# A change to a kernel

A Trainium2 kernel in raw Bass. Each change is traced through the code before it is run; then its result is given, and at the end why.

## The inputs

From the reference program:

~~~python
D_MODEL = 2048
BATCH = 1
SEQ = 256
DEPTH = 1
M_HEADS = 4
M_HEAD_DIM = 256
M_WIDTH = M_HEADS * M_HEAD_DIM
M_CHUNK = 64
M_CONV = 4
A_HEADS = 8
A_HEAD_DIM = 128
A_WIDTH = A_HEADS * A_HEAD_DIM
MOBA_BLOCK = 256
MOBA_TOPK = 3
Q_CHUNK = 16
REL_BUCKETS = 32
REL_MAX_DIST = 128
N_GROUPS = 4
EXP_PER_GROUP = 8
N_EXPERTS = N_GROUPS * EXP_PER_GROUP
TOP_K_IN_GROUP = 2
D_FF_EXPERT = 256
N_BRANCH = 2
RMS_EPS = 1e-6
LN_EPS = 1e-5
IN_COLS = 4 * M_WIDTH + 2 * M_HEADS + 3 * A_WIDTH + N_BRANCH * D_MODEL
kernel_name = 'hybrid_mlstm_moba_hmoe'
_drawn_inputs = setup_inputs
def setup_inputs(seed: int = 0) -> dict:
    key = jax.random.key(seed)
    ks = jax.random.split(key, 20)
    f32 = jnp.float32
    def nrm(k, shape, scale):
        return jax.random.normal(k, shape, f32) * scale
    i_bias = nrm(ks[4], (DEPTH, M_HEADS), 0.1)
    f_bias = jnp.linspace(3.0, 6.0, M_HEADS, dtype=f32)[None, :] + nrm(ks[5], (DEPTH, M_HEADS), 0.1)
    return {
        'x': nrm(ks[0], (BATCH, SEQ, D_MODEL), 1.0),
        'norm1_g': 1.0 + nrm(ks[1], (DEPTH, D_MODEL), 0.02),
        'w_in': nrm(ks[2], (DEPTH, D_MODEL, IN_COLS), D_MODEL ** -0.5),
        'conv_w': nrm(ks[3], (DEPTH, M_CONV, 2 * M_WIDTH), M_CONV ** -0.5),
        'if_bias': jnp.concatenate([i_bias, f_bias], axis=-1),
        'mnorm_g': 1.0 + nrm(ks[6], (DEPTH, M_WIDTH), 0.02),
        'w_branch_m': nrm(ks[7], (DEPTH, M_WIDTH, D_MODEL), M_WIDTH ** -0.5),
        'w_branch_a': nrm(ks[8], (DEPTH, A_WIDTH, D_MODEL), A_WIDTH ** -0.5),
        'w_out': nrm(ks[9], (DEPTH, D_MODEL, D_MODEL), D_MODEL ** -0.5),
        'rel_bias': nrm(ks[10], (REL_BUCKETS, A_HEADS), 0.5),
        'norm2_g': 1.0 + nrm(ks[11], (DEPTH, D_MODEL), 0.02),
        'w_grp': nrm(ks[12], (DEPTH, D_MODEL, N_GROUPS), D_MODEL ** -0.5),
        'b_grp': nrm(ks[13], (DEPTH, N_GROUPS), 0.01),
        'w_exp': nrm(ks[14], (DEPTH, D_MODEL, N_EXPERTS), D_MODEL ** -0.5),
        'b_exp': nrm(ks[15], (DEPTH, N_EXPERTS), 0.01),
        'w1': nrm(ks[16], (DEPTH, N_EXPERTS, D_MODEL, D_FF_EXPERT), D_MODEL ** -0.5),
        'w3': nrm(ks[17], (DEPTH, N_EXPERTS, D_MODEL, D_FF_EXPERT), D_MODEL ** -0.5),
        'w2': nrm(ks[18], (DEPTH, N_EXPERTS, D_FF_EXPERT, D_MODEL), D_FF_EXPERT ** -0.5),
        'final_g': 1.0 + nrm(ks[19], (D_MODEL,), 0.02),
    }
def setup_inputs(seed=0):
    import zlib
    import numpy as np
    out = dict(_drawn_inputs(seed))
    spreads = {}
    factors = {'mnorm_g': 3.285, 'b_grp': 4.928, 'b_exp': 11.581, 'final_g': 8.509, 'norm2_g': 2.76}
    for name, (base, spread) in spreads.items():
        noise = np.random.default_rng([zlib.crc32(name.encode()), seed]).standard_normal(out[name].shape)
        drawn = base * np.exp(spread * noise) if base else spread * noise
        out[name] = __import__('jax').numpy.asarray(drawn.astype(out[name].dtype))
    for name, factor in factors.items():
        out[name] = (out[name] * factor).astype(out[name].dtype)
    return out
~~~

## The kernel

This version passes the check below. Parts that the changes do not touch are left out, as marked.

~~~python
from contextlib import ExitStack, contextmanager
import numpy as np
import concourse.bass as bass
from concourse import mybir
F32 = mybir.dt.float32
F32R = mybir.dt.float32r
I32 = mybir.dt.int32
ALU = mybir.AluOpType
ACT = mybir.ActivationFunctionType
AX = mybir.AxisListType
ds = bass.ds
P = 128
T = 256
TT = T // P
D = 2048
DC = D // P
M_HEADS, M_DIM = 4, 256
M_WIDTH = M_HEADS * M_DIM
# ... lines 19 to 21 left out
BUCKETS, MAX_DIST = 32, 128
GROUPS, PER_GROUP = 4, 8
EXPERTS = GROUPS * PER_GROUP
# ... lines 25 to 27 left out
MASKED = -1e30
# ... lines 29 to 33 left out
UNIT = 256
HALF_K = DC // 2
# ... lines 36 to 42 stand in the diff
UNITS_VO = 2 * M_WIDTH // UNIT
UNITS_VA = A_WIDTH // UNIT
UNITS_GATES = 2 * D // UNIT
UNITS_BRANCH = D // UNIT
UNITS_OUT = D // UNIT
UNIT_QKA = UNITS_QK
UNIT_VO = UNIT_QKA + UNITS_QKA
# ... lines 50 to 53 left out
UNITS = UNIT_OUT + UNITS_OUT
HALVES = 2 * UNITS
SLOTS = 64
PAIRS = 2 * T
CHUNKS = T // SLOTS
GROUPS_OUT = TT * D // 512
N_PAIRS = EXPERTS // 2
# ... lines 61 to 68 left out
    half = BUCKETS // 2
# ... lines 70 to 73 left out
def first_unit(i, u):
    return isinstance(i, int) and i == 0 and u == 0
# ... lines 76 to 79 left out
        self.eng, self.sem, self.n, self.loops = eng, sem, 0, []
    def done(self, ins):
        ins.then_inc(self.sem, 1)
        self.n += 1
        value = self.n
        for i, per in self.loops:
            value = i * per + value
        self.eng.wait_ge(self.sem, value)
# ... lines 88 to 97 left out
def layer(nc, x, norm1_g, w_in, conv_w, if_bias, mnorm_g, w_branch_m, w_branch_a, w_out, rel_bias,
          norm2_g, w_grp, b_grp, w_exp, b_exp, w1, w3, w2, final_g, onehot, out):
    ctx = ExitStack()
    with ctx:
        place = {"at": 2048, "end": 229 * 1000}
        def sb(name, shape, dt=F32, at=None):
            size = int(np.prod(shape[1:])) * 4
            where = place["at"] if at is None else at
            if at is None:
                place["at"] += (size + 31) // 32 * 32
            assert where + size <= place["end"], (name, where + size)
            return nc.alloc_sbuf_tensor_at(name, shape, dt, offset=where)
        def sem(name):
            return ctx.enter_context(nc.semaphore(name))
        KB = 1024
        AT_TOK = place["at"]
        AT_ACT = AT_TOK + 24 * KB
        AT_WRAW = AT_ACT + 32 * KB
        AT_WSPLIT = AT_WRAW + 32 * KB
        AT_GATES = AT_WSPLIT + 32 * KB
        AT_QK = AT_GATES + 32 * KB
# ... lines 119 to 123 left out
        wsplit = sb("wsplit", [P, 2, HALF_K, 2, UNIT], F32R, at=AT_WSPLIT)
        gates = sb("gates", [P, 2 * DC, T], at=AT_GATES)
        xin = sb("xin", [P, TT, D], at=AT_GATES)
# ... lines 127 to 132 stand in the diff
        w2s = [[sb("w2_a0", [P, FC, D], at=AT_QK + 16 * KB), sb("w2_b0", [P, FC, D], at=AT_WRAW + 32 * KB)],
               [sb("w2_a1", [P, FC, D], at=AT_W2), sb("w2_b1", [P, FC, D], at=AT_WRAW + 48 * KB)]]
        x2lo = sb("x2lo", [P, TT, D], F32R, at=AT_QK)
        x2hi = sb("x2hi", [P, TT, D], F32R, at=AT_TOK)
# ... lines 137 to 139 left out
        ident = sb("ident", [P, P])
# ... lines 141 to 143 left out
        before = sb("before", [P, P])
# ... lines 145 to 150 left out
        AT_PHASE = place["at"]
        pick = sb("pick", [M_HEADS, M_HEADS, P])
# ... lines 153 to 155 left out
        lsg = sb("lsg", [P, TT, M_HEADS])
# ... lines 157 to 163 stand in the diff
        mean_var = sb("mean_var", [P, TT, 2])
        expm = sb("expm", [P, TT, M_HEADS])
# ... lines 166 to 176 stand in the diff
        wif = sb("wif", [P, DC, 2, 2 * M_HEADS], F32R, at=AT_EARLY + 1024)
# ... lines 178 to 186 left out
        osum = sb("osum", [P, TT, UNIT], at=AT_CONV + 8 * KB)
        sqs = sb("sqs", [P, TT, UNIT], at=AT_CONV + 10 * KB)
        x2u = sb("x2u", [P, 2, TT, UNIT], at=AT_CONV + 12 * KB)
        x2T = sb("x2T", [P, 2, 2, T], at=AT_CONV + 16 * KB)
        xsq = sb("xsq", [P, TT, D], at=AT_QK)
        place["at"] = AT_PHASE
        wrt = sb("wrt", [P, DC, 64], at=AT_CONV)
        iota_s = sb("iota_s", [P, PAIRS], at=AT_PHASE)
        fold_r = sb("fold_r", [P, GROUPS + EXPERTS], at=AT_CONV + 6400)
        lgT = sb("lgT", [P, T], at=AT_CONV + 6656)
        place["at"] = AT_PHASE + 2 * KB + 256
        brt = sb("brt", [P, GROUPS + EXPERTS])
        sq2 = sb("sq2", [P, TT, UNITS_OUT])
        lr = sb("lr", [P, TT, GROUPS + EXPERTS])
        iota_e = sb("iota_e", [P, EXPERTS])
        AT_HID = place["at"]
        place["at"] += 2 * KB
        iota_c = sb("iota_c", [P, CHUNKS, SLOTS])
        assert place["at"] - 3 * KB - 256 < AT_CONV, "what is written while w_out streams"
        rt = sb("rt", [P, 5, TT, EXPERTS])
# ... lines 207 to 212 stand in the diff
        AT_ONES_R = place["at"]
# ... lines 214 to 242 left out
        hidT = sb("hidT", [P, FC, P], at=AT_HID)
# ... lines 244 to 249 stand in the diff
        raw_loaded = [sem(f"raw_loaded{i}") for i in range(RAW)]
        rounded, split, used, acc_free = sem("rounded"), sem("split"), sem("used"), sem("acc_free")
        dve_s, pool_s = sem("dve_step"), sem("pool_step")
        squares, normed, turned, hi_ready, bank_free, first_rounded = (sem(n) for n in (
# ... lines 254 to 256 left out
        rev_summed, rev_ready, rev_stored, flip_loaded = (sem(n) for n in (
            "rev_summed", "rev_ready", "rev_stored", "bias_loaded"))
        conv_ready, conv_sig, first_tap, silu_done = (sem(n) for n in (
            "conv_ready", "conv_sigmoid", "first_tap", "silu_done"))
# ... lines 261 to 268 stand in the diff
            "logits_summed", "scores_summed", "decay_arg", "decay_exp"))
        negmax, prob_exp, prob_ready, scored_ready = (sem(n) for n in (
# ... lines 271 to 276 left out
        x2_loaded, x2_ready, moe_par, iotas = (sem(n) for n in (
            "x2_loaded", "x2_ready", "expert_params_loaded", "iotas_ready"))
        squares2, x2_turned, x2T_ready, routed, wrt_ready = (sem(n) for n in (
            "squares2", "x2_turned", "x2T_ready", "router_summed", "router_weights_ready"))
        x2hi_ready, x2lo_ready = sem("x2hi_ready"), sem("x2lo_ready")
        lg_summed, lg_ready = sem("logits_by_expert_summed"), sem("logits_by_expert_copied")
        gexp_go, gexp_done, mk_ready, rank_summed, sel_ready, xg_summed, xg_act, xg_dve, tab_ready = (
# ... lines 284 to 286 left out
        w13_loaded = [[sem(f"{w}_loaded_{h}") for h in ("first", "second")] for w in ("w1", "w3")]
        w2_loaded = [sem(f"w2_loaded{slot}") for slot in range(2)]
        w2_last = [sem(f"w2_last_piece{n}_loaded") for n in range(4)]
        w2_fourteenth = [sem(f"w2_pair14_piece{n}_loaded") for n in range(4)]
# ... lines 291 to 297 stand in the diff
        mix_ready, mix_turned, slots_ready, scattered, added, ys_rounded = (sem(n) for n in (
            "mix_ready", "mix_turned", "slots_ready", "scattered", "added", "ye_rounded"))
        fing_loaded, squares3, squares_total, out_stored, x2g_ready = (sem(n) for n in (
# ... lines 301 to 308 left out
        x_v = x.rearrange("(t p) d -> p t d", p=P)
# ... lines 310 to 321 left out
        LAST = N_PAIRS - 1
# ... lines 323 to 328 left out
        def all_evicted(eng, end):
# ... lines 330 to 335 stand in the diff
            with eng.If(most < SLOTS + 1):
# ... lines 337 to 341 left out
        def passes(eng, chunks, steps=None, per=0):
# ... lines 343 to 352 left out
        def _(sp):
# ... lines 354 to 359 left out
            def pair(col, half):
                for q in range(PAIR_HALVES):
                    load(q, win_v[:, q % 2, :, ds(col + (q // 2) * UNIT, UNIT)],
                         None if half is None else half + q)
# ... lines 364 to 383 left out
            with sp.Fori(0, UNITS_BRANCH // 2) as i:
                for q in range(PAIR_HALVES):
# ... lines 386 to 395 stand in the diff
            def load_part(b, e, part):
                w, h = divmod(part, 2)
# ... lines 398 to 549 left out
        def _(act):
# ... lines 551 to 563 left out
            def round_ahead(u, unit, i, last=False):
                for q in (2 * u + 2, 2 * u + 3):
                    round_half(q, i * 16 + (16 * (unit // 2 + q // RAW) + 16),
                               i * PAIR_HALVES + (2 * unit + q))
# ... lines 568 to 606 left out
            for u in range(2):
                round_ahead(u, UNIT_QKA, 0)
            act.wait_ge(absf_ready, 1)
# ... lines 610 to 619 stand in the diff
                round_ahead(u % 2, UNIT_VA, u // 2)
            round_one(UNIT_VA, 4, UNITS_VA // 2 - 1)
            act.wait_ge(mt_ready, 1)
            act.activation(expm[:], expm[:], ACT.Exp, scale=-1.0).then_inc(expm_ready, 1)
# ... lines 624 to 670 left out
            act.dma_start(brt[:, 0:GROUPS], b_grp.partition_broadcast(P)).then_inc(moe_par, 16)
            act.dma_start(brt[:, GROUPS:], b_exp.partition_broadcast(P)).then_inc(moe_par, 16)
            def x2T_copy(u, n):
                act.wait_ge(x2_turned, n + 1)
# ... lines 675 to 691 stand in the diff
# ... lines 692 to 729 left out
            def ys_round(s, n, end):
                act.wait_ge(y_summed, s * 4 + (end + 1))
                act.activation(ys_hi[:, n * 512:end * 512], ps[:, 2 + n:2 + end].rearrange("p a n -> p (a n)"),
# ... lines 733 to 739 stand in the diff
# ... lines 740 to 768 left out
        def _(pe):
# ... lines 770 to 802 left out
            def act_of(q, k):
                return act_split[:, (q % 2) * HALF_K + k]
# ... lines 805 to 833 left out
            def stage_pair(kind, unit, i):
                for q in range(PAIR_HALVES):
                    half(kind, q, i * PAIR_HALVES + (2 * unit + q), i * 2 + (unit + q // 2))
            def stage(kind, unit, start, units):
                with pe.Fori(start, units // 2) as i:
                    stage_pair(kind, unit, i)
# ... lines 840 to 865 left out
# ... lines 866 to 882 stand in the diff
                last = pe.transpose(ps[0:M_HEADS, 7, t * P:(t + 1) * P], negM[:, t], ident[:])
            last.then_inc(negM_turned, 1)
# ... lines 885 to 953 left out
            def turn_x2(u, n):
                pe.wait_ge(x2_ready, n + 2)
                for c in range(2):
                    for t in range(TT):
                        last = pe.transpose(ps[:, u, c * T + t * P:c * T + (t + 1) * P],
                                            x2u[:, u, t, c * P:(c + 1) * P], ident[:])
                last.then_inc(x2_turned, 1)
            def route(i, u):
                pe.wait_ge(x2T_ready, i * 2 + (u + 1))
# ... lines 963 to 975 stand in the diff
# ... lines 976 to 985 left out
# ... lines 986 to 998 stand in the diff
            chosen = mk[:].rearrange("p t e -> p (t e)")
            pe.matmul(ps[:, 1, TT * EXPERTS:2 * TT * EXPERTS], ones_r[:], chosen, start=True, stop=True)
            pe.matmul(ps[:, 1, 0:TT * EXPERTS], before_r[:], chosen, start=True, stop=True).then_inc(rank_summed, 1)
# ... lines 1002 to 1005 left out
            for n in range(WARM_SELECT):
# ... lines 1007 to 1013 stand in the diff
# ... lines 1014 to 1093 left out
            def experts(chunks):
                if chunks > 1:
                    def pair_in_chunks(i, load_no, slot, pieces=None):
                        with pe.Fori(0, chunks) as c:
                            s = i * chunks + c
                            hidden(i, s, xe)
# ... lines 1100 to 1105 stand in the diff
                        pair_in_chunks(j * 2 + 2, j + 1, 0)
                    pair_in_chunks(LAST - 2, N_PAIRS // 2 - 2, 1)
                    pair_in_chunks(LAST - 1, None, 0, w2_fourteenth)
                    pair_in_chunks(LAST, None, 1, w2_last)
# ... lines 1110 to 1115 stand in the diff
                                      for groups in ((0, 1), (2, 3), (), (4, 5))])
# ... lines 1117 to 1144 left out
        def _(dve):
# ... lines 1146 to 1261 left out
            def token_unit(unit, i, u, start):
                split_one(unit, 2 * u + 2, i)
                dve.wait_ge(used, i * PAIR_HALVES + (2 * unit + 2 * u + 2))
                sum_halves([tok_f[:, ds(start + (t * M_WIDTH + u * UNIT), UNIT)] for t in range(TT)],
                           [ps[:, 2 * u + t] for t in range(TT)])
                split_one(unit, 2 * u + 3, i)
# ... lines 1268 to 1284 stand in the diff
                dve.tensor_reduce(negM[:, 1, 2 * n:2 * n + 2], prob[:, :, P:T], AX.X, ALU.max)
                steps.done(dve.tensor_reduce(stat[:, 50:52], rows[:, :, 0:P], AX.X, ALU.max))
                steps.done(dve.tensor_tensor(negM[:, 1, 2 * n:2 * n + 2], negM[:, 1, 2 * n:2 * n + 2], stat[:, 50:52], ALU.max))
            dve.tensor_scalar(negM[:], negM[:], 0.0, -1.0, ALU.max, ALU.mult).then_inc(negM_ready, 1)
# ... lines 1289 to 1416 left out
            n_r = GROUPS + EXPERTS
            def router_weights():
# ... lines 1419 to 1422 left out
                dve.wait_ge(y_ready, UNITS_BRANCH + 1)
# ... lines 1424 to 1430 stand in the diff
                    dve.wait_ge(used, 2 * UNIT_OUT + u + 3)
# ... lines 1432 to 1449 stand in the diff
                    if isinstance(i, int):
                        split_one(UNIT_OUT, 2 * u + 3, i)
# ... lines 1452 to 1455 left out
                    else:
# ... lines 1457 to 1497 stand in the diff
                last = dve.scalar_tensor_tensor(lr[:, t], ps[:, 3, t * 64:t * 64 + n_r], stat[:, 22 + t:23 + t], brt[:],
                                                ALU.mult, ALU.add)
# ... lines 1500 to 1521 stand in the diff
# ... lines 1522 to 1566 left out
            def starts_of(i, c, places=((0, 0), (1, 0), (0, 1), (1, 1))):
                return [dve.value_load(starts_i[0:1, t:t + 1, ds(i * 2 + b, 1), ds(c, 1)], min_val=0, max_val=PAIRS)
                        for t, b in places]
            def keep_of(i, c):
                for b in range(2):
                    last = dve.tensor_scalar(keep[:, b], iota_c[:, ds(c, 1)].rearrange("p c s -> p (c s)"),
                                             totals[:, 0, ds(i * 2 + b, 1)], None, ALU.is_lt)
                return last
            def kept(b, n):
# ... lines 1576 to 1586 stand in the diff
                    dve.tensor_copy(xe[b][:], xg[:, :, ds(starts_at[2 * b + 1], SLOTS)])
                    dve.drain()
                    steps_x.done(dve.copy_predicated(xe[b][:], kept(b, DC), spare_slots))
                    dve.sem_inc(xe_ready, 1)
            def first_tokens(starts_at, half):
                first_second, second_first, second_second = starts_at
                ks = slice(half * (DC // 2), (half + 1) * (DC // 2))
# ... lines 1594 to 1653 left out
            def final_squares(groups):
                for g in groups:
# ... lines 1656 to 1658 left out
                    dve.scalar_tensor_tensor(fin[:, t, cols], x2[:, t, cols], 1.0, x2[:, t, cols], ALU.mult, ALU.mult,
                                             accum_out=sq2[:, t, n:n + 1]).then_inc(squares3, 1)
            def experts(chunks):
                steps_x.n, steps.n = 0, routing_steps
                if chunks > 1:
# ... lines 1664 to 1667 left out
# ... lines 1668 to 1674 stand in the diff
# ... lines 1675 to 1677 left out
                    dve.wait_ge(added, N_PAIRS * chunks * GROUPS_OUT + 1)
# ... lines 1679 to 1688 left out
# ... lines 1689 to 1711 stand in the diff
# ... lines 1712 to 1752 left out
~~~

## The check

Each version is built for the chip and then run in the instruction-level simulator with its race detector on. The run must end, and the outputs must be finite and agree with the reference within bounds. A version can fail by a data race, a semaphore race, a deadlock, NaN or inf, wrong values, a read of memory that it has not written, or a refusal by the build. The simulator fills memory that was never written with NaN and refuses most reads of bytes that still belong to an earlier tile.

## Change 1, to the kernel above

~~~diff
--- before.py
+++ after.py
@@ -36,7 +36,7 @@
 RAW = 4
 PAIR_HALVES = 4
 WARM = 12
-WARM_ROUTE, WARM_SELECT = 18, 6
+WARM_ROUTE, WARM_SELECT = 11, 3
 HALF_LEAD, NO_LEAD = 5, 8
 UNITS_QK = 2 * M_WIDTH // UNIT
 UNITS_QKA = 2 * A_WIDTH // UNIT
@@ -127,6 +127,7 @@
         qk = sb("qk", [P, 32, T], at=AT_QK)
         br_split = sb("br_split", [P, DC, 2, T], F32R, at=AT_QK)
         x2 = sb("x2", [P, TT, D], at=AT_TOK)
+        x_unit = sb("x_unit", [P, 4, TT, UNIT], at=AT_TOK + 16 * KB)
         xg = sb("xg", [P, DC, PAIRS + SLOTS], at=AT_TOK + 16 * KB)
         w13 = [sb("w13_a", [P, 2, DC, FF], at=AT_GATES), sb("w13_b", [P, 2, DC, FF], at=AT_WRAW)]
         AT_W2 = (place["end"] - 16 * KB) // 32 * 32
@@ -157,7 +158,7 @@
         lst = sb("lst", [P, TT, M_HEADS])
         cum = sb("cum", [P, TT, M_HEADS])
         aa = sb("aa", [P, TT, M_HEADS])
-        aaT = negMT = sb("row_by_head", [M_HEADS, T])
+        negMT = sb("row_by_head", [M_HEADS, T])
         negM = sb("negM", [P, TT, M_HEADS])
         pick_now = sb("pick_now", [M_HEADS, P])
         bn = sb("bn", [P, TT, 6])
@@ -166,11 +167,14 @@
         AT_CONV = place["at"]
         bias_at = sb("bias_at", [P, A_HEADS, T])
         qk_now = sb("qk_now", [P, 8, T])
+        AT_VA_NOW = place["at"]
         va_now = sb("va_now", [P, TT, 2 * A_DIM])
         vm_now = sb("vm_now", [P, TT, M_DIM + 1])
         decay = scored = sb("decay", [P, REV])
         prob = probT = sb("prob", [P, 2, REV])
+        AT_HM = place["at"]
         hm = sb("hm", [P, TT, M_DIM])
+        aa_rows = [sb("aa_rows_01", [P, 2, T], at=AT_VA_NOW), sb("aa_rows_23", [P, 2, T], at=AT_HM)]
         AT_EARLY = AT_CONV + 20 * KB
         param_rows = sb("param_rows", [PARAM_ROWS, P], at=AT_EARLY)
         wif_raw = sb("wif_raw", [P, DC, 2 * M_HEADS], at=AT_EARLY + 512)
@@ -207,6 +211,9 @@
         sc = sb("sc", [P, 12, TT])
         table = sb("table", [P, TT, EXPERTS])
         oh = sb("oh", [P, TT, 2, EXPERTS])
+        top = sb("top", [P, TT, 8], at=AT_HID)
+        place_of_top = sb("place_of_top", [P, TT, 8], mybir.dt.uint32, at=AT_HID + 64)
+        choice = sb("choice", [P, TT, 2], at=AT_HID + 128)
         mk = sb("mk", [P, TT, EXPERTS], F32R)
         wt = sb("wt", [P, TT, EXPERTS])
         rank = sb("rank", [P, TT, EXPERTS])
@@ -244,6 +251,7 @@
         hid = sb("hid", [P, FC * P], at=AT_HID + KB)
         ps = ctx.enter_context(nc.psum_tensor("ps", [P, 8, 512], F32))
         rev_dram = nc.dram_tensor("rev_dram", (A_HEADS, REV), F32, kind="Internal").ap()
+        aa_dram = nc.dram_tensor("aa_dram", (M_HEADS, T), F32, kind="Internal").ap()
         x_loaded = [sem("x_loaded_0"), sem("x_loaded_1")]
         par_loaded, late_loaded = sem("par_loaded"), sem("late_params_loaded")
         ident_ready, consts = sem("ident_ready"), sem("consts_ready")
@@ -261,8 +269,8 @@
         if_products, if_copied, if_summed, absf_ready, expf_ready, onef_ready, lnf_ready, ls_ready, cum_summed, aa_ready = (
  sem(n) for n in ("if_products", "if_copied", "if_summed", "absf_ready", "expf_ready", "onef_ready", "lnf_ready",
                              "ls_ready", "cum_summed", "aa_ready"))
-        aa_turned, aaT_ready, aa_spread, negM_ready, negM_turned, negMT_ready, mt_ready, expm_ready = (
-            sem(n) for n in ("aa_turned", "aaT_ready", "aa_spread", "negM_ready", "negM_turned",
+        aa_stored, aa_loaded, negM_ready, negM_turned, negMT_ready, mt_ready, expm_ready = (
+            sem(n) for n in ("aa_stored", "aa_rows_loaded", "negM_ready", "negM_turned",
                              "negMT_ready", "mt_ready", "expm_ready"))
         o_ready, staged = sem("o_sigmoid_ready"), sem("staged")
         logits, scores, decay_arg, decay_exp = (sem(n) for n in (
@@ -291,7 +299,9 @@
         xe_ready, h_parts, sg_ready, hid_ready, hid_turned, hidT_ready, y_summed, ys_ready = (
             sem(n) for n in ("xe_ready", "hidden_parts", "hidden_sigmoid", "hid_ready", "hid_turned",
                              "hidT_ready", "ye_summed", "ye_ready"))
-        first_quarter = sem("first_quarter_of_w1_used")
+        first_quarter, x2_summed = sem("first_quarter_of_w1_used"), sem("x2_summed")
+        tile_summed, tile_added, tile_turned, tile_copied = (sem(n) for n in (
+            "last_unit_first_tile_summed", "last_unit_first_tile_added", "last_unit_tile_turned", "last_unit_tile_copied"))
         rms_diag_ready, rms_summed, rank_read, x2_whole, x2_final, sel_first, w3_last = (sem(n) for n in (
             "rms_diag_ready", "rms_row_summed", "ranks_and_rms_row_read", "x2_whole", "x2_final", "first_choice_marked",
             "w3_last_quarter_loaded"))
@@ -330,6 +340,12 @@
             on_dve = sum(d < end for d in DVE_GATHERED)
             eng.wait_ge(xg_act, end - on_dve)
             eng.wait_ge(xg_dve, on_dve)
+        def as_chunks(unit):
+            return unit.rearrange("p t (q c) -> p t c q", c=DC)
+        def by_unit(part, n):
+            return part[:].rearrange("p t (c q) -> p t c q", c=DC)[:, :, :, ds(n * (UNIT // DC), UNIT // DC)]
+        def residual(i, u):
+            return x_unit[:, ds((i % 2) * 2 + u, 1)].rearrange("p a t n -> p (a t) n")
         def by_most(eng, experts):
             eng.wait_ge(tab_ready, 1)
             most = eng.value_load(most_i[0:1, 0:1], min_val=0, max_val=T)
@@ -386,10 +402,16 @@
                     load(q, (wbm_v, wba_v)[q % 2][:, :, ds(i * (2 * UNIT) + (q // 2) * UNIT, UNIT)],
                          i * PAIR_HALVES + 2 * UNIT_BRANCH + q)
             sp.wait_ge(br_lo, M_HEADS + 1)
-            sp.dma_start(x2[:], x_v).then_inc(x2_loaded, 16)
+            for n in range(4):
+                sp.dma_start(x_unit[:, n], x_v[:, :, n * UNIT:(n + 1) * UNIT]).then_inc(x2_loaded, 16)
             for q in range(PAIR_HALVES):
                 load(q, wout_v[:, q // 2, :, (q % 2) * UNIT:(q % 2 + 1) * UNIT], 2 * UNIT_OUT + q)
-            with sp.Fori(1, UNITS_OUT // 2) as i:
+            for i in range(1, UNITS_OUT // 2):
+                if i >= 2:
+                    sp.wait_ge(x2_ready, 2 * i - 1)
+                    for u in range(2):
+                        n = 2 * i + u
+                        sp.dma_start(x_unit[:, n % 4], x_v[:, :, n * UNIT:(n + 1) * UNIT]).then_inc(x2_loaded, 16)
                 for q in range(PAIR_HALVES):
                     load(q, wout_v[:, q % 2, :, ds(i * (2 * UNIT) + (q // 2) * UNIT, UNIT)],
                          i * PAIR_HALVES + 2 * UNIT_OUT + q)
@@ -610,10 +632,23 @@
             act.activation(lsg[:], lsg[:], ACT.Exp, scale=-1.0).then_inc(expf_ready, 1)
             act.wait_ge(onef_ready, 1)
             act.activation(lsg[:], lsg[:], ACT.Ln).then_inc(lnf_ready, 1)
-            for unit, start, units in ((UNIT_QKA, 1, UNITS_QKA), (UNIT_VO, 0, UNITS_VO)):
-                with act.Fori(start, units // 2) as i:
+            def round_stage(unit, start, end):
+                with act.Fori(start, end) as i:
                     for u in range(2):
                         round_ahead(u, unit, i)
+            round_stage(UNIT_QKA, 1, UNITS_QKA // 2)
+            for u in range(2):
+                round_ahead(u, UNIT_VO, 0)
+            act.wait_ge(aa_ready, 1)
+            for t in range(TT):
+                act.dma_start(bass.AP(tensor=aa_dram.tensor, offset=t * P, ap=[[1, P], [T, M_HEADS]]),
+                              aa[:, t], allow_slow_non_contiguous=True).then_inc(aa_stored, 16)
+            round_stage(UNIT_VO, 1, UNITS_VO // 2 - 1)
+            act.wait_ge(aa_stored, 16 * TT)
+            for n in range(2):
+                act.dma_start(aa_rows[n][:].rearrange("p h t -> p (h t)"),
+                              bass.AP(tensor=aa_dram.tensor, offset=2 * n * T, ap=[[0, P], [1, 2 * T]])).then_inc(aa_loaded, 16)
+            round_stage(UNIT_VO, UNITS_VO // 2 - 1, UNITS_VO // 2)
             act.wait_ge(acc_free, UNIT_VA)
             act.activation(tok[:, 1], tok[:, 1], ACT.Sigmoid).then_inc(o_ready, 1)
             for u in range(UNITS_VA - 1):
@@ -675,17 +710,20 @@
                 act.activation(x2T[:, u], ps[:, u], ACT.Copy).then_inc(x2T_ready, 1)
             def out_unit(i, u, end=False):
                 n = i * 2 + u
-                cols = ds(i * (2 * UNIT) + u * UNIT, UNIT)
                 if not (end and u == 1):
                     round_one(UNIT_OUT, 2 * u + 3, i)
                 if not first_unit(i, u):
                     x2T_copy(1 - u, n - 1)
                 if not end:
                     round_one(UNIT_OUT, 2 * u + 4, i)
+                if end and u == 1:
+                    for t in range(TT):
+                        act.wait_ge(tile_turned, t + 1)
+                        act.activation(x2T[:, u, :, t * P:(t + 1) * P],
+                                       ps[:, u].rearrange("p (c t) -> p c t", c=2)[:, :, t * P:(t + 1) * P],
+                                       ACT.Copy).then_inc(tile_copied, 1)
                 act.wait_ge(x2_ready, n + 2)
-                if end and u == 1:
-                    x2T_copy(u, n)
-                act.activation(x2hi[:, :, cols], x2u[:, u], ACT.Copy).then_inc(x2hi_ready, 1)
+                act.activation(by_unit(x2hi, n), as_chunks(x2u[:, u]), ACT.Copy).then_inc(x2hi_ready, 1)
                 if end and u == 1:
                     return
                 if not first_unit(i, u):
@@ -733,7 +771,10 @@
                                ACT.Copy).then_inc(ys_rounded, 1)
             def experts(chunks):
                 act.activation(spare[:], ident[:, 0:1], ACT.Sigmoid)
-                act.wait_ge(x2_whole, TT)
+                for t in range(TT):
+                    act.wait_ge(x2_summed, 4 * t + 4)
+                    for n in range(4):
+                        act.activation(x2[:, t, n * 512:(n + 1) * 512], ps[:, 4 + n], ACT.Copy).then_inc(x2_whole, 1)
                 with act.Fori(0, N_PAIRS if chunks > 1 else LAST) as i:
                     with passes(act, chunks) as c:
                         s = i * chunks + c
@@ -866,17 +907,7 @@
             pe.matmul(ps[:, 5, 0:4], upto[:], lst[:, 0], start=True, stop=True)
             pe.matmul(ps[:, 5, 4:8], ones[:], lst[:, 0], start=True, stop=False)
             pe.matmul(ps[:, 5, 4:8], upto[:], lst[:, 1], start=False, stop=True).then_inc(cum_summed, 1)
-            stage(token_half, UNIT_VO, 0, UNITS_VO - 2)
-            pe.wait_ge(aa_ready, 1)
-            for t in range(TT):
-                last = pe.transpose(ps[0:M_HEADS, 6, t * P:(t + 1) * P], aa[:, t], ident[:])
-            last.then_inc(aa_turned, 1)
-            stage_pair(token_half, UNIT_VO, UNITS_VO // 2 - 1)
-            pe.wait_ge(aaT_ready, 1)
-            for h in range(M_HEADS):
-                last = pe.matmul(ps[:, 4 + h // 2, (h % 2) * T:(h % 2 + 1) * T], pick[:, h], aaT[:],
-                                 start=True, stop=True)
-            last.then_inc(aa_spread, 1)
+            stage(token_half, UNIT_VO, 0, UNITS_VO)
             stage(token_half, UNIT_VA, 0, UNITS_VA)
             pe.wait_ge(negM_ready, 1)
             for t in range(TT):
@@ -963,13 +994,52 @@
                 for c in range(2):
                     last = pe.matmul(ps[c * 64:(c + 1) * 64, 2, 0:T],
                                      wrt[:, ds(i * 4 + (2 * u + c), 1)].rearrange("p c n -> p (c n)"), x2T[:, u, c],
-                                     start=first_unit(i, u), stop=i == UNITS_OUT // 2 - 1 and u == 1)
+                                     start=first_unit(i, u), stop=i == UNITS_OUT // 2 - 1 and u == 0)
                 return last
+            def last_half():
+                q = PAIR_HALVES - 1
+                pe.wait_ge(split, HALVES)
+                w = wsplit[:, q % 2]
+                def tile(t, ks):
+                    for k in ks:
+                        a, bank = act_of(q, k), ps[:, 6 + t, 0:UNIT]
+                        hi, lo = (a[:, part, t * P:(t + 1) * P] for part in range(2))
+                        pe.matmul(bank, hi, w[:, k, 0], start=False, stop=False)
+                        pe.matmul(bank, hi, w[:, k, 1], start=False, stop=False)
+                        last = pe.matmul(bank, lo, w[:, k, 0], start=False, stop=k == HALF_K - 1)
+                    return last
+                def turn_tile(t):
+                    for c in range(2):
+                        last = pe.transpose(ps[:, 1, c * T + t * P:c * T + (t + 1) * P],
+                                            x2u[:, 1, t, c * P:(c + 1) * P], ident[:])
+                    last.then_inc(tile_turned, 1)
+                def logits_of(t):
+                    to = ps[:, 3, t * 64:t * 64 + n_r]
+                    pe.matmul(to, lgT[:, t * P:(t + 1) * P], fold_r[:], start=True, stop=False)
+                    pe.wait_ge(tile_copied, t + 1)
+                    for c in range(2):
+                        last = pe.matmul(to, x2T[:, 1, c, t * P:(t + 1) * P], wrt[:, DC - 2 + c, 0:n_r], start=False, stop=c == 1)
+                    return last
+                tile(0, range(HALF_K)).then_inc(tile_summed, 1)
+                turn_x2(0, UNITS_OUT - 2)
+                tile(1, range(HALF_K // 2))
+                route(UNITS_OUT // 2 - 1, 0).then_inc(lg_summed, 1)
+                pe.wait_ge(tile_added, 1)
+                turn_tile(0)
+                tile(1, range(HALF_K // 2, HALF_K)).then_inc(used, 1)
+                pe.wait_ge(lg_ready, 1)
+                logits_of(0)
+                pe.wait_ge(x2_ready, UNITS_OUT + 1)
+                turn_tile(1)
+                logits_of(1).then_inc(routed, 1)
             def out_pair(i, end=False):
                 for u in range(2):
                     kind = token_half_in_place if end and u == 1 else token_half
                     half(kind, 2 * u, i * PAIR_HALVES + (2 * UNIT_OUT + 2 * u), i * 2 + (UNIT_OUT + u), bank=4)
                     route(i - 1, u)
+                    if end and u == 1:
+                        last_half()
+                        continue
                     half(kind, 2 * u + 1, i * PAIR_HALVES + (2 * UNIT_OUT + 2 * u + 1), None, bank=4)
                     turn_x2(1 - u, i * 2 + (u - 1))
             pe.wait_ge(acc_free, UNIT_OUT - 1)
@@ -986,13 +1056,6 @@
             with pe.Fori(2, UNITS_OUT // 2 - 1) as i:
                 out_pair(i)
             out_pair(UNITS_OUT // 2 - 1, end=True)
-            turn_x2(1, UNITS_OUT - 1)
-            route(UNITS_OUT // 2 - 1, 0)
-            route(UNITS_OUT // 2 - 1, 1).then_inc(lg_summed, 1)
-            pe.wait_ge(lg_ready, 1)
-            for t in range(TT):
-                last = pe.matmul(ps[:, 3, t * 64:t * 64 + n_r], lgT[:, t * P:(t + 1) * P], fold_r[:], start=True, stop=True)
-            last.then_inc(routed, 1)
             for n in range(WARM_ROUTE):
                 pe.matmul(ps[:, 6, 0:P], ident[:], ident[:], start=True, stop=True)
             pe.wait_ge(mk_ready, 1)
@@ -1007,7 +1070,7 @@
                 pe.matmul(ps[:, 6, 0:P], ident[:], ident[:], start=True, stop=True)
             pe.wait_ge(sel_ready, 1)
             pe.wait_ge(x2lo_ready, UNITS_OUT)
-            parts = [part[:].rearrange("p t (q c) -> p t c q", c=DC) for part in (x2hi, x2lo)]
+            parts = [part[:].rearrange("p t (c q) -> p t c q", c=DC) for part in (x2hi, x2lo)]
             def gather(c, t):
                 for k, part in enumerate(parts):
                     last = pe.matmul(ps[:, gather_bank(c), t * T:(t + 1) * T], part[:, t, c], sel[:, t], start=k == 0,
@@ -1100,6 +1163,7 @@
                             turn(s)
                             rows(load_no, s, slot, pieces=pieces)
                             scatter(s, 0, range(GROUPS_OUT))
+                    pe.wait_ge(x2_whole, 4 * TT)
                     pair_in_chunks(0, 0, 0)
                     with pe.Fori(0, N_PAIRS // 2 - 2) as j:
                         pair_in_chunks(j * 2 + 1, j, 1)
@@ -1110,6 +1174,7 @@
                     return
                 hidden(0, 0, (xg[:, :, PAIRS:], xe_first))
                 turn(0)
+                pe.wait_ge(x2_whole, 4 * TT)
                 rows(0, 0, 0)
                 def hidden_and_scatter(i, half):
                     hidden(i, i, xe, [[lambda groups=groups: scatter(i - 1, half, groups)]
@@ -1268,17 +1333,14 @@
             def vo_pair(i):
                 for u in range(2):
                     token_unit(UNIT_VO, i, u, (i // 2) * (TT * M_WIDTH) + (i % 2) * (2 * UNIT))
-            with dve.Fori(0, UNITS_VO // 2 - 1) as i:
+            with dve.Fori(0, UNITS_VO // 2) as i:
                 vo_pair(i)
-            dve.wait_ge(aa_turned, 1)
-            dve.tensor_copy(aaT[:], ps[0:M_HEADS, 6, 0:T]).then_inc(aaT_ready, 1)
-            vo_pair(UNITS_VO // 2 - 1)
             token_unit(UNIT_VA, 0, 0, 2 * TT * M_WIDTH)
-            dve.wait_ge(aa_spread, 1)
+            dve.wait_ge(aa_loaded, 16 * 2)
             mask_2 = mask_ts[:].unsqueeze(1).to_broadcast([P, 2, P])
             for n in range(2):
                 token_unit(UNIT_VA, n, 1 - n, n * 2 * UNIT + 2 * TT * M_WIDTH)
-                rows = ps[:, 4 + n].rearrange("p (h s) -> p h s", h=2)
+                rows = aa_rows[n]
                 dve.tensor_tensor(prob[:, :, 0:P], rows[:, :, 0:P], mask_2, ALU.add)
                 steps.done(dve.tensor_tensor(prob[:, :, P:T], rows[:, :, P:T], mask_2, ALU.add))
                 dve.tensor_reduce(negM[:, 0, 2 * n:2 * n + 2], prob[:, :, 0:P], AX.X, ALU.max)
@@ -1424,7 +1486,6 @@
                 dve.tensor_tensor(fold_r[:], ident[:, 0:n_r], ident[:, 64:64 + n_r], ALU.add)
                 dve.tensor_copy(ones_r[:], ones[:])
                 dve.tensor_copy(before_r[:], before[:])
-            dve.wait_ge(x2_loaded, 16)
             def out_sums(i, u, then_split=None):
                 n = i * 2 + u
                 if isinstance(i, int) and i == 0:
@@ -1432,18 +1493,17 @@
                 else:
                     dve.wait_ge(used, i * PAIR_HALVES + (2 * UNIT_OUT + 2 * u + 2))
                 dve.wait_ge(x2_ready, n + 1)
+                dve.wait_ge(x2_loaded, 64 if isinstance(i, int) and i == 0 else i * 32 + 32)
                 sum_halves([osum[:, t] for t in range(TT)], [ps[:, 4 + 2 * u + t] for t in range(TT)])
                 if then_split:
                     split_one(UNIT_OUT, then_split, i)
                 dve.wait_ge(acc_free, n + (UNIT_OUT + 1))
                 if not (isinstance(i, int) and i == 0):
                     dve.wait_ge(x2T_ready, n - 1)
-                dve.tensor_tensor(x2u[:, u], x2[:, :, ds(i * (2 * UNIT) + u * UNIT, UNIT)], osum[:],
-                                  ALU.add).then_inc(x2_ready, 1)
-            def x2_split(n, u, start):
+                dve.tensor_tensor(x2u[:, u], residual(i, u), osum[:], ALU.add).then_inc(x2_ready, 1)
+            def x2_split(n, u):
                 dve.wait_ge(x2hi_ready, n + 1)
-                cols = ds(start, UNIT)
-                dve.tensor_tensor(x2lo[:, :, cols], x2u[:, u], x2hi[:, :, cols].bitcast(F32),
+                dve.tensor_tensor(by_unit(x2lo, n), as_chunks(x2u[:, u]), by_unit(x2hi, n).bitcast(F32),
                                   ALU.subtract).then_inc(x2lo_ready, 1)
             def out_pair(i):
                 for u in range(2):
@@ -1457,41 +1517,33 @@
                         out_sums(i, u, 2 * u + 3)
                         split_one(UNIT_OUT, 2 * u + 4, i)
                     if not first_unit(i, u):
-                        x2_split(i * 2 + (u - 1), 1 - u, i * (2 * UNIT) + (u - 1) * UNIT)
+                        x2_split(i * 2 + (u - 1), 1 - u)
             out_pair(0)
             with dve.Fori(1, UNITS_OUT // 2 - 1) as i:
                 out_pair(i)
             split_half(3, HALVES - 1)
             out_sums(UNITS_OUT // 2 - 1, 0)
-            x2_split(UNITS_OUT - 3, 1, D - 3 * UNIT)
+            x2_split(UNITS_OUT - 3, 1)
             dve.wait_ge(squares2, UNITS_OUT - 1)
-            x2_split(UNITS_OUT - 2, 0, D - 2 * UNIT)
+            x2_split(UNITS_OUT - 2, 0)
             dve.wait_ge(x2T_ready, UNITS_OUT - 2)
             dve.wait_ge(x2lo_ready, UNITS_OUT - 2)
+            def last_add(t, added, value):
+                dve.tensor_tensor(x2u[:, 1, t], ps[:, 6 + t, 0:UNIT], x_unit[:, 3, t], ALU.add).then_inc(added, 1)
+                dve.wait_ge(added, value)
+                return dve.scalar_tensor_tensor(sqs[:, t], x2u[:, 1, t], 1.0, x2u[:, 1, t], ALU.mult, ALU.mult,
+                                                accum_out=sq2[:, t, UNITS_OUT - 1:])
+            dve.wait_ge(tile_summed, 1)
+            last_add(0, tile_added, 1)
+            dve.wait_ge(lg_summed, 1)
+            dve.tensor_copy(lgT[:], ps[:, 2, 0:T]).then_inc(lg_ready, 1)
             dve.wait_ge(used, HALVES)
-            for t in range(TT):
-                last = dve.tensor_tensor(x2u[:, 1, t], ps[:, 6 + t, 0:UNIT], x2[:, t, D - UNIT:], ALU.add)
-            last.then_inc(x2_ready, 1)
-            dve.wait_ge(x2_ready, UNITS_OUT + 1)
-            for t in range(TT):
-                last = dve.scalar_tensor_tensor(sqs[:, t], x2u[:, 1, t], 1.0, x2u[:, 1, t], ALU.mult, ALU.mult,
-                                                accum_out=sq2[:, t, UNITS_OUT - 1:])
-            steps.done(last)
+            steps.done(last_add(1, x2_ready, UNITS_OUT + 1))
             steps.done(dve.tensor_reduce(stat[:, 20:22], sq2[:], AX.X, ALU.add))
             rms(20, 22, TT, M_HEADS + 3)
-            GMAX, GNEG, GSUM, EMAX, E2MAX, E_DIFF, E_EXP, FIRST, W_1, W_2 = range(10)
+            GMAX, GNEG, GSUM, _, _, E_DIFF, E_EXP, FIRST, W_1, W_2 = range(10)
             def by_token(row, n):
                 return sc[:, row].unsqueeze(2).to_broadcast([P, TT, n])
-            def first_of(chosen, values, top, n):
-                iota_n = iota_e[:, 0:n].unsqueeze(1).to_broadcast([P, TT, n])
-                for t in range(TT):
-                    last = dve.scalar_tensor_tensor(rt[:, 1, t, 0:n], values[:, t], sc[:, top, t:t + 1], iota_e[:, 0:n],
-                                                    ALU.is_ge, ALU.mult)
-                steps.done(last)
-                steps.done(dve.tensor_reduce(sc[:, FIRST], rt[:, 1, :, 0:n], AX.X, ALU.min))
-                steps.done(dve.tensor_tensor(chosen, iota_n, by_token(FIRST, n), ALU.is_equal))
-            dve.wait_ge(lg_summed, 1)
-            dve.tensor_copy(lgT[:], ps[:, 2, 0:T]).then_inc(lg_ready, 1)
             dve.wait_ge(routed, 1)
             dve.wait_ge(iotas, 1)
             for t in range(TT):
@@ -1500,22 +1552,33 @@
             steps.done(last)
             g_log, e_log = lr[:, :, 0:GROUPS], lr[:, :, GROUPS:]
             steps.done(dve.tensor_reduce(sc[:, GMAX], g_log, AX.X, ALU.max))
-            first_of(rt[:, 2, :, 0:GROUPS], g_log, GMAX, GROUPS)
-            steps.done(dve.tensor_scalar(rt[:, 2, :, 0:GROUPS], rt[:, 2, :, 0:GROUPS], -MASKED, MASKED, ALU.mult, ALU.add))
+            for t in range(TT):
+                last = dve.scalar_tensor_tensor(rt[:, 1, t, 0:GROUPS], g_log[:, t], sc[:, GMAX, t:t + 1], iota_e[:, 0:GROUPS],
+                                                ALU.is_ge, ALU.mult)
+            steps.done(last)
+            steps.done(dve.tensor_reduce(sc[:, FIRST], rt[:, 1, :, 0:GROUPS], AX.X, ALU.min))
+            for t in range(TT):
+                last = dve.tensor_scalar(rt[:, 2, t, 0:GROUPS], iota_e[:, 0:GROUPS], sc[:, FIRST, t:t + 1], MASKED,
+                                         ALU.not_equal, ALU.mult)
+            steps.done(last)
             for t in range(TT):
                 last = dve.tensor_tensor(rt[:, 0, t].rearrange("p (g e) -> p g e", g=GROUPS),
                                          e_log[:, t].rearrange("p (g e) -> p g e", g=GROUPS),
                                          rt[:, 2, t, 0:GROUPS].unsqueeze(2).to_broadcast([P, GROUPS, PER_GROUP]), ALU.add)
             steps.done(last)
-            steps.done(dve.tensor_reduce(sc[:, EMAX], rt[:, 0], AX.X, ALU.max))
+            for t in range(TT):
+                last = dve.max(top[:, t], rt[:, 0, t])
+            steps.done(last)
+            for t in range(TT):
+                last = dve.max_index(place_of_top[:, t], top[:, t], rt[:, 0, t])
+            steps.done(last)
+            steps.done(dve.tensor_copy(choice[:], place_of_top[:, :, 0:2]))
+            steps.done(dve.tensor_tensor(oh[:], iota_s[:, 0:EXPERTS].unsqueeze(1).unsqueeze(1).to_broadcast([P, TT, 2, EXPERTS]),
+                                         choice[:].unsqueeze(3).to_broadcast([P, TT, 2, EXPERTS]), ALU.is_equal))
+            dve.tensor_tensor(mk[:], oh[:, :, 0], oh[:, :, 1], ALU.add).then_inc(mk_ready, 1)
             dve.tensor_scalar(sc[:, GNEG], sc[:, GMAX], -1.0, None, ALU.mult).then_inc(gexp_go, 1)
-            first_of(oh[:, :, 0], rt[:, 0], EMAX, EXPERTS)
-            steps.done(dve.scalar_tensor_tensor(rt[:, 0], oh[:, :, 0], 2 * MASKED, rt[:, 0], ALU.mult, ALU.add))
-            steps.done(dve.tensor_reduce(sc[:, E2MAX], rt[:, 0], AX.X, ALU.max))
-            dve.tensor_tensor(sc[:, E_DIFF], sc[:, E2MAX], sc[:, EMAX], ALU.subtract).then_inc(gexp_go, 1)
-            first_of(oh[:, :, 1], rt[:, 0], E2MAX, EXPERTS)
-            dve.tensor_tensor(mk[:], oh[:, :, 0], oh[:, :, 1], ALU.add).then_inc(mk_ready, 1)
-            x2_split(UNITS_OUT - 1, 1, D - UNIT)
+            dve.tensor_tensor(sc[:, E_DIFF], top[:, :, 1], top[:, :, 0], ALU.subtract).then_inc(gexp_go, 1)
+            x2_split(UNITS_OUT - 1, 1)
             for t in range(TT):
                 last = dve.tensor_scalar(rms_diag[:, t], ident[:], stat[:, 22 + t:23 + t], None, ALU.mult)
             last.then_inc(rms_diag_ready, 1)
@@ -1576,11 +1639,15 @@
                 return keep[:, b].bitcast(I32).unsqueeze(1).to_broadcast([P, n, SLOTS])
             def make_x2():
                 for t in range(TT):
-                    dve.tensor_tensor(x2[:, t], x2hi[:, t].bitcast(F32), x2lo[:, t].bitcast(F32), ALU.add).then_inc(x2_whole, 1)
-                dve.wait_ge(x2_whole, TT)
-            def copy_tokens(starts_at, i, c, s):
+                    for n in range(4):
+                        if t > 0:
+                            dve.wait_ge(x2_whole, n + 1)
+                        hi, lo = (part[:, t].bitcast(F32).rearrange("p (c q) -> p c q", c=DC)[:, :, 32 * n:32 * n + 32]
+                                  for part in (x2hi, x2lo))
+                        dve.tensor_tensor(ps[:, 4 + n].rearrange("p (q c) -> p c q", c=DC), hi, lo, ALU.add).then_inc(x2_summed, 1)
+                dve.wait_ge(x2_whole, 4 * TT)
+            def copy_tokens(starts_at, s):
                 dve.wait_ge(h_parts, s * PARTS + 1)
-                steps_x.done(keep_of(i, c))
                 spare_slots = xg[:, :, PAIRS:]
                 for b in range(2):
                     steps_x.done(dve.tensor_copy(spare_slots, xg[:, :, ds(starts_at[2 * b], SLOTS)]))
@@ -1668,7 +1735,9 @@
                     with steps_x.loop(0, N_PAIRS, 7 * chunks) as i:
                         with steps_x.loop(0, chunks, 7) as c:
                             s = i * chunks + c
-                            copy_tokens(starts_of(i, c), i, c, s)
+                            starts_at = starts_of(i, c)
+                            steps_x.done(keep_of(i, c))
+                            copy_tokens(starts_at, s)
                             make_mix(i, c, s)
                             slots(s, 0, s * GROUPS_OUT + 1)
                             gate(s)
@@ -1689,23 +1758,29 @@
                 make_x2()
                 slots(0, 0)
                 gate(0)
+                starts_at = starts_of(1, 0)
+                steps_x.done(keep_of(1, 0))
                 up(0)
-                copy_tokens(starts_of(1, 0), 1, 0, 1)
+                copy_tokens(starts_at, 1)
                 make_mix(1, 0, 1)
-                def pair(i, half):
+                def pair(i, half, next_pair=True):
                     ys_split(i - 1)
                     slots(i, half, (i - 1) * GROUPS_OUT + 1)
                     add(i - 1, (0, 1, 2, 3))
                     gate(i)
+                    starts_at = None
+                    if next_pair:
+                        starts_at = starts_of(i + 1, 0)
+                        steps_x.done(keep_of(i + 1, 0))
                     up(i)
                     add(i - 1, (4, 5, 6, 7))
+                    return starts_at
                 with steps_x.loop(0, N_PAIRS // 2 - 1, 14) as j:
                     for n in (1, 2):
                         i = j * 2 + n
-                        pair(i, n % 2)
-                        copy_tokens(starts_of(i + 1, 0), i + 1, 0, i + 1)
+                        copy_tokens(pair(i, n % 2), i + 1)
                         make_mix(i + 1, 0, i + 1)
-                pair(LAST, 1)
+                pair(LAST, 1, next_pair=False)
                 ys_split_part(LAST * 2 + 1, 0, 1)
                 ys_split_part(LAST * 2 + 2, 1, 2)
                 tail_add((0, 1))
~~~

### Trace

1. The hunks, in order.
- Constants: `WARM_ROUTE`, `WARM_SELECT` become 11 and 3.
- `x_unit` [P,4,2,256] is 8 KiB at `AT_TOK + 16 * KB`. `aaT` goes. `aa_rows` lie at `AT_VA_NOW` and `AT_HM`. `top`, `place_of_top`, `choice` sit at `AT_HID`.
- `aa_dram`, `aa_stored` and `aa_loaded` replace the `aa` turn and spread. New: `x2_summed`, four `tile_*` semaphores.
- SP: x arrives as units on `x2_loaded`, four first, then two at i=2 and two at i=3.
- ACT: the VO rounding loop is split around the `aa` DMAs; `out_unit` copies by tile; `x2hi` is stored chunk-major; `experts` copies banks 4–7 to `x2`.
- PE: `aa` work removed, `last_half` added, gather view changed, waits on `x2_whole` of 8.
- DVE: `residual`, `x2_split`, `last_add`, top-k by `max`/`max_index`, `make_x2` through PSUM, `keep_of` moved.

2. Does `x_unit` collide with other bytes? `x2hi` is 2·2048·4 = 16 KiB from `AT_TOK`, so it ends where `x_unit` starts. `x_unit` fills 16–24 KiB, the va part of the token buffer (`start` 2·2·1024·4 bytes = 16 KiB). SP waits `br_lo` of 5 and has already issued all branch loads. The late ones reuse raw slots whose earlier halves were consumed with attention results, which points to va being dead; the exact producers are left out. `xg` shares the bytes but is filled only after routing, later than the last read of `x_unit[:, 3]`.

3. The `aa` path. ACT waits `aa_ready`, stores two DMAs, then waits `16 * TT` = 32, the full total, before the broadcast loads; DVE waits 32, again the full total. `round_ahead` covers i=0 and `round_stage` 1–2, 3 of VO, so all four trips remain. `aa_ready` needs only earlier ACT work and `cum_summed`, issued before the VO stage, so no cycle appears. Who else uses the `va_now` and `hm` bytes at that time is in left-out lines.

4. Residual slots. `residual(i,u)` is slot (i%2)·2+u: units 0–3 in slots 0–3, units 4, 5 in 0, 1, units 6, 7 in 2, 3. `x2_ready` reaches n+2 after unit n, as `turn_x2` waits `n + 2`. At i=2, `sp.wait_ge(x2_ready, 2 * i - 1)` is 3: unit 1 done, slots 0 and 1 free. At i=3 it is 5: unit 3 done, slots 2 and 3 free. The slot reuse is ordered.

5. Can the count in `x2_loaded` be met by the wrong DMAs? The first four loads give 64, and i=0 waits 64, a full total. Loads of units 4, 5 come only after `x2_ready` 3, so after that wait. Then i=2 waits `i * 32 + 32` = 96, meant for units 4 and 5.
Loads of units 6, 7 increment the same semaphore and are issued at `x2_ready` 5, after unit 3. Unit 3's add waited `x2_loaded` only to 64 (i=1: 32+32). Nothing on that path requires loads 4 and 5 to have landed. SP itself never waits on `x2_loaded`; between them it issues only weight loads, and the `x2_ready` wait concerns DVE.

6. Following that schedule: loads 4, 5 are in flight, unit 3 finishes, SP issues loads 6, 7. The semaphore holds 64 and four DMAs each owe 16. DVE's wait for 96 can be met by 6 and 7, or by partial counts of all four. DVE would then add `x_unit[:, 0]` before its bytes land. Could the common SP queue order them? The Trainium skill's DMA page says completion is not FIFO per issuing engine, and that two in-flight DMAs sharing a semaphore can meet such a wait early. So the wait at 96 is not tied to its increments. The final 128 is a full total and is sound.

7. The kernel elsewhere separates such loads: `x_loaded_0/1`, `raw_loaded{i}`, `w2_last_piece{n}`. `x2_loaded` now lacks that separation.

8. `last_half`. Tile 0 accumulates in bank 6, tile 1 in bank 7; DVE reads bank 6 after `tile_summed` while PE writes 7. `turn_tile(0)` writes bank 1 after `route(2,1)` waited `x2T_ready` 6, so ACT's copy of unit 5 is finished. `turn_tile(1)` follows `logits_of(0)`, which waits `tile_copied` 1, so ACT has left bank 1. `x2_ready` reaches 9 as both ACT and PE expect.
Bank 2 is read after `lg_summed`; `stop` now falls on unit 6. Bank 3: t=1's `start=True` clears bits after group 0 is complete, so its data survive, as the PSUM page of the Trainium skill describes. Chunks 14, 15 plus the folded `lgT` give all 16. Cycle check: tile 0, `tile_added`, `lg_summed` (needs `x2T_ready` 7, copied by ACT before it waits `tile_turned`), `lg_ready`, `routed`: acyclic.

9. Layout. d = q·16+c. `as_chunks` gives q of 16 per unit; `by_unit` places them at n·16 in each c block; gather takes block c; `make_x2` uses q from 32n for 512 columns. These agree. PSUM writes are fp32. ACT overwrites `x2[:, t]` only after all four sums of that t (`4 * t + 4`); DVE reuses bank 4+n after `x2_whole` n+1. Whether earlier readers of banks 4–7 have finished rests on left-out lines.

10. Routing. The mask is 0 for the chosen group and -1e30 otherwise. `max` gives descending values, `max_index` uint32 indices, converted by `tensor_copy`. `top` is written after `routed`, so any overlap with `wrt` is dead. `E_DIFF` is second minus first, as before; `gexp_go` keeps its order of two. `iota_s` must start at 0; its writer is left out.

11. `keep_of` moves ahead of `up(i)`, still on DVE; each pair keeps one such step, so the 7 per trip and 14 per loop hold. The last pair skips it.

12. Weighing: the printed lines close the PSUM hand-offs and layout. The open place is `x2_loaded`: the wait at 96 in trip i=2 can be met by loads of units 6 and 7, with no edge to prevent it. The race is in the synchronisation itself, so a detector should report it even where timing favours the right order. The forecast is a semaphore race; the main doubt is whether the detector takes same-queue DMA increments as ordered.

Verdict before the run: it fails with a semaphore race (chance of passing: 34 in 100).

### Result

The version passed the check. It also gave the right result on a Trainium2 chip.

## Why change 1 passed

A near version was refused by the build:

~~~text
AssertionError: matmul: the stationary operand (lhsT) lowers to [[4096, 128], [256, 8], [1, 16]], which must be a [K, M] pattern with exactly one free dimension (got 3 dims including the partition dim); slice or rearrange lhsT so its free dims merge (the compiler back end: "RHS AP can only have one free dimension")
  line 1825, in kernel: layer(nc, *args)
  line 804, in layer: @block.tensor
  line 1078, in _: gather(c, t)
  line 1071, in gather: last = pe.matmul(ps[:, gather_bank(c), t * T:(t + 1) * T], part[:, t, c], sel[:, t], start=k == 0,
~~~

From that version to this one (the hunks that bear on the fault; 7 others are left out):

~~~diff
--- before.py
+++ after.py
@@ -128,4 +128,5 @@
         br_split = sb("br_split", [P, DC, 2, T], F32R, at=AT_QK)
         x2 = sb("x2", [P, TT, D], at=AT_TOK)
+        x_unit = sb("x_unit", [P, 4, TT, UNIT], at=AT_TOK + 16 * KB)
         xg = sb("xg", [P, DC, PAIRS + SLOTS], at=AT_TOK + 16 * KB)
         w13 = [sb("w13_a", [P, 2, DC, FF], at=AT_GATES), sb("w13_b", [P, 2, DC, FF], at=AT_WRAW)]
@@ -340,10 +341,10 @@
             eng.wait_ge(xg_act, end - on_dve)
             eng.wait_ge(xg_dve, on_dve)
-        def as_channels(unit):
-            return unit.rearrange("p t (q c) -> p t q c", c=DC)
-        def by_chunk_in_unit(unit):
-            return unit.rearrange("p t (c q) -> p t q c", c=DC)
-        def sum_bank(h):
-            return 4 + 2 * (h % 2)
+        def as_chunks(unit):
+            return unit.rearrange("p t (q c) -> p t c q", c=DC)
+        def by_unit(part, n):
+            return part[:].rearrange("p t (c q) -> p t c q", c=DC)[:, :, :, ds(n * (UNIT // DC), UNIT // DC)]
+        def residual(i, u):
+            return x_unit[:, ds((i % 2) * 2 + u, 1)].rearrange("p a t n -> p (a t) n")
         def by_most(eng, experts):
             eng.wait_ge(tab_ready, 1)
@@ -402,8 +403,14 @@
                          i * PAIR_HALVES + 2 * UNIT_BRANCH + q)
             sp.wait_ge(br_lo, M_HEADS + 1)
-            sp.dma_start(x2[:], x_v).then_inc(x2_loaded, 16)
+            for n in range(4):
+                sp.dma_start(x_unit[:, n], x_v[:, :, n * UNIT:(n + 1) * UNIT]).then_inc(x2_loaded, 16)
             for q in range(PAIR_HALVES):
                 load(q, wout_v[:, q // 2, :, (q % 2) * UNIT:(q % 2 + 1) * UNIT], 2 * UNIT_OUT + q)
-            with sp.Fori(1, UNITS_OUT // 2) as i:
+            for i in range(1, UNITS_OUT // 2):
+                if i >= 2:
+                    sp.wait_ge(x2_ready, 2 * i - 1)
+                    for u in range(2):
+                        n = 2 * i + u
+                        sp.dma_start(x_unit[:, n % 4], x_v[:, :, n * UNIT:(n + 1) * UNIT]).then_inc(x2_loaded, 16)
                 for q in range(PAIR_HALVES):
                     load(q, wout_v[:, q % 2, :, ds(i * (2 * UNIT) + (q // 2) * UNIT, UNIT)],
@@ -718,5 +724,5 @@
                                        ACT.Copy).then_inc(tile_copied, 1)
                 act.wait_ge(x2_ready, n + 2)
-                act.activation(by_chunk_in_unit(x2hi[:, :, cols]), as_channels(x2u[:, u]), ACT.Copy).then_inc(x2hi_ready, 1)
+                act.activation(by_unit(x2hi, n), as_chunks(x2u[:, u]), ACT.Copy).then_inc(x2hi_ready, 1)
                 if end and u == 1:
                     return
@@ -766,9 +772,8 @@
             def experts(chunks):
                 act.activation(spare[:], ident[:, 0:1], ACT.Sigmoid)
-                for h in range(2 * TT):
-                    act.wait_ge(x2_summed, h + 1)
-                    act.activation(x2[:, h // 2, h % 2 * (D // 2):(h % 2 + 1) * (D // 2)],
-                                   ps[:, sum_bank(h):sum_bank(h) + 2].rearrange("p a n -> p (a n)"),
-                                   ACT.Copy).then_inc(x2_whole, 1)
+                for t in range(TT):
+                    act.wait_ge(x2_summed, 4 * t + 4)
+                    for n in range(4):
+                        act.activation(x2[:, t, n * 512:(n + 1) * 512], ps[:, 4 + n], ACT.Copy).then_inc(x2_whole, 1)
                 with act.Fori(0, N_PAIRS if chunks > 1 else LAST) as i:
                     with passes(act, chunks) as c:
@@ -1066,5 +1071,5 @@
             pe.wait_ge(sel_ready, 1)
             pe.wait_ge(x2lo_ready, UNITS_OUT)
-            parts = [part[:].rearrange("p t (u c q) -> p t c u q", c=DC, q=UNIT // DC) for part in (x2hi, x2lo)]
+            parts = [part[:].rearrange("p t (c q) -> p t c q", c=DC) for part in (x2hi, x2lo)]
             def gather(c, t):
                 for k, part in enumerate(parts):
@@ -1490,4 +1494,5 @@
                     dve.wait_ge(used, i * PAIR_HALVES + (2 * UNIT_OUT + 2 * u + 2))
                 dve.wait_ge(x2_ready, n + 1)
+                dve.wait_ge(x2_loaded, 64 if isinstance(i, int) and i == 0 else i * 32 + 32)
                 sum_halves([osum[:, t] for t in range(TT)], [ps[:, 4 + 2 * u + t] for t in range(TT)])
                 if then_split:
@@ -1496,11 +1501,9 @@
                 if not (isinstance(i, int) and i == 0):
                     dve.wait_ge(x2T_ready, n - 1)
-                dve.tensor_tensor(x2u[:, u], x2[:, :, ds(i * (2 * UNIT) + u * UNIT, UNIT)], osum[:],
-                                  ALU.add).then_inc(x2_ready, 1)
-            def x2_split(n, u, start):
+                dve.tensor_tensor(x2u[:, u], residual(i, u), osum[:], ALU.add).then_inc(x2_ready, 1)
+            def x2_split(n, u):
                 dve.wait_ge(x2hi_ready, n + 1)
-                cols = ds(start, UNIT)
-                dve.tensor_tensor(by_chunk_in_unit(x2lo[:, :, cols]), as_channels(x2u[:, u]),
-                                  by_chunk_in_unit(x2hi[:, :, cols].bitcast(F32)), ALU.subtract).then_inc(x2lo_ready, 1)
+                dve.tensor_tensor(by_unit(x2lo, n), as_chunks(x2u[:, u]), by_unit(x2hi, n).bitcast(F32),
+                                  ALU.subtract).then_inc(x2lo_ready, 1)
             def out_pair(i):
                 for u in range(2):
@@ -1636,15 +1639,12 @@
                 return keep[:, b].bitcast(I32).unsqueeze(1).to_broadcast([P, n, SLOTS])
             def make_x2():
-                for h in range(2 * TT):
-                    t, first = h // 2, h % 2 * (D // 2)
-                    if h >= 2:
-                        dve.wait_ge(x2_whole, h - 1)
-                    for u in range(D // 2 // UNIT):
-                        cols = slice(first + u * UNIT, first + (u + 1) * UNIT)
-                        hi, lo = (part[:, t, cols].bitcast(F32).rearrange("p (c q) -> p q c", c=DC) for part in (x2hi, x2lo))
-                        last = dve.tensor_tensor(ps[:, sum_bank(h) + u // 2, u % 2 * UNIT:(u % 2 + 1) * UNIT].rearrange(
-                            "p (q c) -> p q c", c=DC), hi, lo, ALU.add)
-                    last.then_inc(x2_summed, 1)
-                dve.wait_ge(x2_whole, 2 * TT)
+                for t in range(TT):
+                    for n in range(4):
+                        if t > 0:
+                            dve.wait_ge(x2_whole, n + 1)
+                        hi, lo = (part[:, t].bitcast(F32).rearrange("p (c q) -> p c q", c=DC)[:, :, 32 * n:32 * n + 32]
+                                  for part in (x2hi, x2lo))
+                        dve.tensor_tensor(ps[:, 4 + n].rearrange("p (q c) -> p c q", c=DC), hi, lo, ALU.add).then_inc(x2_summed, 1)
+                dve.wait_ge(x2_whole, 4 * TT)
             def copy_tokens(starts_at, s):
                 dve.wait_ge(h_parts, s * PARTS + 1)
~~~

The easiest place to break is the chunk-major `x2hi`. The near version kept a unit's columns together (`"p t (u c q) -> p t c u q"`), so `part[:, t, c]` had free dims `[256, 8], [1, 16]`. The message states the rule: `lhsT` may have exactly one free dimension. Now `by_unit` writes 16 columns per unit into each chunk, and `"p t (c q) -> p t c q"` makes `part[:, t, c]` 128 adjacent elements.

That layout spreads unit 0 over all of `x2hi`, which shares bytes with `x2` (both `at=AT_TOK`). Residual columns still to be read there would be overwritten (not run). `x_unit` at `AT_TOK + 16 * KB`, where the 16 KiB of `x2hi` end, prevents it. Later, `act.wait_ge(x2_summed, 4 * t + 4)` holds the overwrite of `x2[:, t]` until all four sums have read that half.

The shared `x2_loaded` likely holds too. Loads 4 and 5 precede the weight loads of `i=2` on SP. DVE calls `split_one(UNIT_OUT, 2 * u + 4, i)` with `i=1`, `u=0` before unit 3. That split consumes a half loaded by that later trip. The DMA page says an increment lands only after every earlier write of its engine; both DMAs have 128 partitions, hence 16 engines.

The trace in hindsight. Step 5 is false where it says "Nothing on that path requires loads 4 and 5 to have landed". It assumed that the weight loads between them bind nothing, and step 6 built the forecast on that.

Printed calls showed a path. `round_one(UNIT_OUT, 2 * u + 4, i)` on ACT and `split_one(UNIT_OUT, 2 * u + 4, i)` on DVE take half 4 of trip 1, which is half 0 of trip 2. DVE reaches unit 3 only after that split, and SP issues loads 6 and 7 only at `x2_ready` 5, after unit 3. The not-FIFO warning cited in step 6 takes a later DMA on one engine against an earlier one on 16; these all use 16. So by the strong-ordering rule 96 is reached by loads 4 and 5.

Step 12 inherits the error. Step 9 found the layouts in agreement but asked neither whether the stationary operand has one free dimension nor why the residual had to leave `x2`.

To carry over. When DMAs of several trips share one semaphore, follow the consumers of later same-queue loads before calling the wait early, and compare engine counts. When a layout of a matmul operand changes, count the stationary operand's free dimensions and check what shares its bytes.
